# A change to a kernel

A Trainium2 kernel in raw Bass. Each change is traced through the code before it is run; then its result is given, and at the end why.

## The inputs

From the reference program:

~~~python
D_MODEL = 1024
BATCH = 1
SEQ = 256
DEPTH = 2
N_CONV_LAYERS = DEPTH // 2
N_ATTN_LAYERS = DEPTH - N_CONV_LAYERS
N_HEADS = 8
HEAD_DIM = D_MODEL // (2 * N_HEADS)
V_HEAD_DIM = 2 * HEAD_DIM
CONV_WIDTH = 31
FFN_CONV_WIDTH = 3
D_FF = ((8 * D_MODEL // 3 + 255) // 256) * 256
N_BUCKETS = 32
MAX_DISTANCE = 128
MAX_EXACT = N_BUCKETS // 2
Q_BLOCK = 128
EPS = 1e-6
N_MIXERS = 2
CHUNK = 64
RMS_EPS = 1e-6
RWKV_HEAD = 64
RWKV_HEADS = D_MODEL // RWKV_HEAD
DECAY_LORA = max(32, int(round(1.8 * D_MODEL ** 0.5 / 32)) * 32)
A_LORA = max(32, int(round(1.8 * D_MODEL ** 0.5 / 32)) * 32)
GATE_LORA = max(32, int(round(0.6 * D_MODEL ** 0.8 / 32)) * 32)
GN_EPS = 64e-5
N_SHIFT_MIX = 6
SGU_BLOCK = 128
D_SGU = D_MODEL
SGU_GROUPS = 8
SGU_GROUP_DIM = D_SGU // SGU_GROUPS
LN_EPS = 1e-5
D_FF_2 = -(-8 * D_MODEL // (3 * 256)) * 256
N_A = (DEPTH + 1) // N_MIXERS + (0 if N_MIXERS == 2 else 0)
N_B = DEPTH // N_MIXERS
_drawn_inputs = setup_inputs
def setup_inputs(seed=0):
    out = dict(first_inputs(seed))
    for name, value in second_inputs(seed + 1).items():
        if name != "x":
            out[name + "_2"] = value
    return out
def setup_inputs(seed=0):
    import zlib
    import numpy as np
    out = dict(_drawn_inputs(seed))
    spreads = {}
    factors = {'cm_b1': 2.966, 'rwkv_gn_b_2': 3.584, 'sgu_b_in_2': 4.847, 'sgu_ln_b_2': 8.0}
    for name, (base, spread) in spreads.items():
        noise = np.random.default_rng([zlib.crc32(name.encode()), seed]).standard_normal(out[name].shape)
        drawn = base * np.exp(spread * noise) if base else spread * noise
        out[name] = __import__('jax').numpy.asarray(drawn.astype(out[name].dtype))
    for name, factor in factors.items():
        out[name] = (out[name] * factor).astype(out[name].dtype)
    return out
~~~

## The kernel

This version passes the check below. Parts that the changes do not touch are left out, as marked.

~~~python
from contextlib import ExitStack
import math
import numpy as np
import concourse.bass as bass
from concourse import mybir
F32 = mybir.dt.float32
F32R = mybir.dt.float32r
ALU = mybir.AluOpType
ACT = mybir.ActivationFunctionType
AX_X = mybir.AxisListType.X
ds = bass.ds
P = 128
D = 1024
T = 256
DC = D // P
DFF = 2816
FC = DFF // P
# ... lines 18 to 36 left out
PHASES = [
    ("conv_up", 16, KT), ("conv_down", 8, KT), ("ffn0_up", 2 * FC, KT), ("ffn0_down", 16, KT_DOWN),
    ("att_v", 8, KT), ("att_k", 8, KT), ("att_q", 8, KT), ("att_out", 8, KT),
    ("ffn1_up", 2 * FC, KT), ("ffn1_down", 16, KT_DOWN),
    ("rw_r", 8, KT), ("rw_k", 8, KT), ("rw_v", 8, KT), ("rw_out", 8, KT),
    ("glu0_up", 2 * FC, KT), ("glu0_down", 16, KT_DOWN),
    ("sgu_v", 8, KT), ("sgu_u", 8, KT), ("sgu_out", 8, KT),
    ("glu1_up", 2 * FC, KT), ("glu1_down", 16, KT_DOWN),
]
NAMES = [n for n, _, _ in PHASES]
START, COUNT, TILES, OWN = {}, {}, {}, {}
# ... lines 48 to 59 left out
for _n, _per, _slots in (("conv_up", 4, 4), ("conv_down", 6, 3), ("ffn0_up", 1, 1), ("ffn0_down", 8, 4),
# ... lines 61 to 66 left out
def riders(name, i, r):
# ... lines 68 to 72 left out
    return [x for x in found if not isinstance(i, int) or x[0] < MODS]
SLOT_USERS = [m % SLOTS for m in range(MOD_START)]
for _n in RIDES:
    for _i in range(COUNT[_n] // SLOTS):
        SLOT_USERS += [s for r in range(SLOTS) for _, s, _ in riders(_n, _i, r)]
# ... lines 78 to 92 left out
CONSTS = [("ident", P), ("ones", P), ("eps", 3), ("heads", P), ("before", P), ("upto", P)] + [(f"level{n}", P) for n in range(7)] \
# ... lines 94 to 99 left out
NCONST = _at
EARLY = CCOL["heads"]
def constants():
# ... lines 103 to 107 left out
    put("ones", np.ones((P, P)))
# ... lines 109 to 119 left out
    put("whole_row", (np.arange(15)[None, :] == 7) * np.ones((P, 1)))
    put("future", np.repeat((np.arange(384)[None, :] < 127) * -1e30, 8, axis=0))
    return out
def program(nc, w8, w11, wmod, par, con, xin, relb, crow, lora_in, lora_out, sgu_ws, sgu_bs, out):
    scratch = nc.dram_tensor("rel_bias_rows", (HEADS, 384), F32, kind="Internal").ap()
    with ExitStack() as ctx:
        used = {}
        def S(name):
            if name not in used:
                used[name] = ctx.enter_context(nc.semaphore(name))
            return used[name]
        base = nc.sbuf_base + (-nc.sbuf_base) % 32
        top = [base]
# ... lines 133 to 145 left out
        con_sb = fixed("con_sb", [P, NCONST])
# ... lines 147 to 165 left out
        OH = at(2, "OH", [P, DC, T], F32R)
        OL = at(3, "OL", [P, DC, T], F32R)
        tmp = at(4, "tmp", [P, 4, 2, T])
        GH = at(5, "GH", [P, FC, T], F32R)
        GL = at(5, "GL", [P, FC, T], F32R, plus=4 * FC * T)
# ... lines 171 to 232 left out
        PS = [ctx.enter_context(nc.psum_tensor(f"ps{n}", [P, 512], F32)) for n in range(8)]
# ... lines 234 to 238 left out
        def const(name, width=P):
            return con_sb[:, CCOL[name]:CCOL[name] + width]
        eps, ln_eps, gn_eps = (con_sb[:, CCOL["eps"] + n:CCOL["eps"] + n + 1] for n in range(3))
        ident, ones, heads_ones = const("ident"), const("ones"), const("heads")
# ... lines 243 to 246 left out
        mod_done = S("mod_done")
# ... lines 248 to 250 left out
        for name in ("conv_up", "conv_down", "ffn0_up", "att_v", "att_q", "att_out", "ffn1_up", "rw_r", "rw_k",
                     "rw_v", "rw_out", "glu0_up", "sgu_v", "sgu_out", "glu1_up"):
# ... lines 253 to 255 left out
        UP = ["ffn0_up", "ffn1_up", "glu0_up", "glu1_up"]
        for k, name in enumerate(("ffn0_down", "ffn1_down", "glu0_down", "glu1_down")):
# ... lines 258 to 273 left out
        def wait(eng, sem, value):
            if isinstance(value, int) and value <= 0:
                return
            eng.wait_ge(sem, value)
        def bodies(eng, name, body, peel_first=False, peel_last=False):
            n = COUNT[name] // SLOTS
            a, b = int(peel_first), n - int(peel_last)
# ... lines 281 to 310 left out
        def _(sp):
            sp.dma_start(cond[:], crow.to_broadcast([P, D])).then_inc(S("c_landed"), 16)
            def load_mod(m, s, slots):
                wait(sp, mod_done, slot_free(m, s) if isinstance(m, int) else m - (slots - 1))
                sp.dma_start(modraw[:, s], wmod[ds(m, 1)].rearrange("a p n -> p (a n)")).then_inc(mod_landed[s], 16)
            def load_unit(name, i, r):
                kt = TILES[name]
                src = w8 if kt == KT else w11
                wait(sp, lo_made, START[name] - 3 + r + 4 * i)
                sp.dma_start(raw[:, r, 0:kt * P], src[ds(OWN[name] + 4 * i + r, 1)].rearrange("a p n -> p (a n)")
                             ).then_inc(raw_landed[r], 16)
            def load_riders(name, i, r):
                for m, s, _ in riders(name, i, r):
                    load_mod(m, s, RIDES[name][2])
            def distance_biases():
# ... lines 326 to 328 left out
                sp.wait_ge(mod_done, 96)
                skewed = bass.AP(tensor=scratch.tensor, offset=0, ap=[[1, P], [384, HEADS], [1, T]])
                sp.dma_start(biasrev[:], skewed).then_inc(S("bias_landed"), 16)
            def lora_weights():
                sp.wait_ge(evac_done, START["rw_r"])
# ... lines 334 to 340 left out
            after_four = {"att_q": distance_biases, "rw_r": lora_weights,
                          "sgu_v": gating_weights}
            sp.dma_start(X[:], xin.rearrange("p (c t) -> p c t", c=DC)).then_inc(x_landed, 16)
            for m in range(MOD_START):
                load_mod(m, m % SLOTS, SLOTS)
                if m == 0:
                    sp.dma_start(con_sb[:, 0:EARLY], con[:, 0:EARLY]).then_inc(con_landed, 16)
                if m == 1:
                    sp.dma_start(par_sb[:], par).then_inc(par_landed, 16)
            for r in range(LEAD):
                load_unit("conv_up", 0, r)
            def body(name, i):
                for r in range(SLOTS):
                    if r >= LEAD or name != "conv_up" or not isinstance(i, int):
                        load_unit(name, i, r)
                    if r == SLOTS - 1:
                        rides = name, i, 0
                    elif isinstance(i, int) and i == 0:
                        before = NAMES[max(NAMES.index(name) - 1, 0)]
                        rides = before, COUNT[before] // SLOTS - 1, r + 1
                    else:
                        rides = name, i - 1, r + 1
                    if rides[0] != name or r == SLOTS - 1 or not isinstance(i, int) or i:
                        load_riders(*rides)
            for name in NAMES:
                if name == "conv_down":
                    sp.dma_start(con_sb[:, EARLY:NCONST], con[:, EARLY:NCONST]).then_inc(S("rest_landed"), 16)
                    sp.dma_start(small[0:32, 16:24], relb).then_inc(S("rest_landed"), 16)
                if name in after_four:
                    body(name, 0)
                    after_four[name]()
                    body(name, 1)
                else:
                    bodies(sp, name, lambda i, last: body(name, i), peel_first=True)
            for c in range(DC):
                wait_x(sp, 7, c)
                sp.dma_start(out[:, c * T:(c + 1) * T], X[:, c]).then_inc(S("stored"), 16)
# ... lines 378 to 383 stand in the diff
                wait(pe, S("cv_ready"), c - 1)
                for j in range(PE_TAPS):
                    ins = pe.matmul(PS[5 + 2 * q][:, 0:T], diags[:, q, j],
                                    upad[:].rearrange("p c t -> p (c t)")[:, ds((PAD + T) * c + j, T)],
                                    start=(j == 0), stop=(j == PE_TAPS - 1))
                ins.then_inc(S("taps_done"), 1)
# ... lines 390 to 396 stand in the diff
                    for r in range(SLOTS):
                        u = start + 4 * i + r
                        k0 = kt * (r % 2) if down else 0
                        bank = PS[r - r % 2 if down else r]
                        pe.wait_ge(lo_made, u + 1)
                        if not (fresh and isinstance(i, int) and i == 0):
                            wait(pe, evac_done, u - 3)
                        elif r == 0:
                            pe.wait_ge(evac_done, start)
                        for k in range(kt):
                            if r == 0 or (down and r == 1):
                                pe.wait_ge(S("hidden_split") if down else operand_ready, ready_at[name] + k0 + k + 1)
                            w = slice(k * P, (k + 1) * P)
                            first = k == 0 and (not down or r % 2 == 0)
                            final = k == kt - 1 and (not down or r % 2 == 1)
# ... lines 412 to 423 stand in the diff
            def norm(n):
                sum_chunks(S("xsq_ready"), DC * n, SQ, T, S("xstat_done"))
            def first_layer(name, n):
                def between(i, r):
                    if isinstance(i, int) and i == 0 and r == 1:
                        pe.wait_ge(S("sq_added"), squares_added(n, True) + DC - 2)
                        pe.matmul(STAT[:, T:2 * T], ones, Y[:, 0], start=True, stop=False)
# ... lines 431 to 462 stand in the diff
                for g in range(count):
                    wait(pe, copied, g - len(banks) + 1)
                    for q in range(4):
                        ins = pe.transpose(PS[banks[g % len(banks)]][:, q * P:(q + 1) * P], src(g, q), ident)
                    ins.then_inc(done, 1)
            pe.wait_ge(evac_done, START["att_k"])
            transposes(4, lambda g, q: V[:, 4 * (g % 2) + q, (g // 2) * P:(g // 2 + 1) * P], (4, 5, 6, 7),
                       S("vt_copied"), S("vt_done"))
            layer("att_q", PH, PL)
            pe.wait_ge(evac_done, START["att_out"])
            pe.wait_ge(S("vt_copied"), 4)
            pe.matmul(PS[5][:, 0:2], ones, small[:, 2:4], start=True, stop=True).then_inc(S("lam_sum"), 1)
            NA = 2 * HEADS
            def scores(n):
                h, qb = n // 2, n % 2
                nk = P * (qb + 1)
                wait(pe, S("att_scaled"), n - 1)
                for c in range(2):
                    rows = slice(HEAD_DIM * c, HEAD_DIM * (c + 1))
                    ins = pe.matmul(PS[2 * (n % 2) + c][:, 0:nk], Q[rows, h, qb * P:(qb + 1) * P], K[rows, h, 0:nk],
                                    start=True, stop=True)
                ins.then_inc(S("att_scores"), 1)
            scores(0)
            for n in range(NA + 2):
                if n + 1 < NA:
                    scores(n + 1)
                if 1 <= n <= NA:
                    m = n - 1
                    pe.wait_ge(S("att_probs"), m + 1)
                    if m == 1:
                        pe.wait_ge(S("lam_ready"), 1)
                    wait(pe, S("aT_copied"), m - 1)
                    for kb in range(m % 2 + 1):
                        ins = pe.transpose(PS[4 + m % 2][:, kb * P:(kb + 1) * P], aa[:, m % 2, kb * P:(kb + 1) * P], ident)
                    ins.then_inc(S("aT_done"), 1)
                if n >= 2:
                    m = n - 2
                    pe.wait_ge(S("aT_copied"), m + 1)
                    wait(pe, S("o_copied"), m - 1)
                    for kb in range(m % 2 + 1):
                        ins = pe.matmul(PS[6 + m % 2][:, 0:P], VT[:, kb, (m // 2) * P:(m // 2 + 1) * P],
                                        aT[:, m % 2, kb * P:(kb + 1) * P], start=(kb == 0), stop=(kb == m % 2))
                    ins.then_inc(S("pv_done"), 1)
            for c in range(HEADS):
                pe.wait_ge(S("osq_ready"), c + 1)
# ... lines 508 to 524 stand in the diff
                                                       (2 * LORA + P, P, 3, 0)]):
                src = min(j, 2)
                for k in range(DC):
                    pe.wait_ge(S("xs_ready"), 3 * k + src + 1)
                    ins = pe.matmul(PS[bank][p0:p0 + width, 0:T], l1[:, k, c0:c0 + width], xs[src][:, k],
# ... lines 530 to 536 stand in the diff
                if b == 0:
                    ins = pe.matmul(bank[:, 0:T], l2[0:LORA, 0, c * P:(c + 1) * P], root[0:LORA, 0], start=True, stop=True)
                elif b == 1:
                    ins = pe.matmul(bank[:, 0:T], l2[LORA:P, 0, c * P:(c + 1) * P], root[LORA:P, 0], start=True, stop=True)
                else:
                    pe.matmul(bank[:, 0:T], l2[:, 1, c * P:(c + 1) * P], root[:, 1], start=True, stop=False)
                    ins = pe.matmul(bank[:, 0:T], l2[:, 2, c * P:(c + 1) * P], inv[:, 0], start=False, stop=True)
                ins.then_inc(S("lora2_done"), 1)
            layer("rw_k", RH2, RL2)
            pe_groups = [slice(2 * g, 2 * g + 2) for g in range(4)]
            def half_sums(dst, src, c):
                w = CCOL["half_row"] + 14 - 2 * c
                return pe.matmul(dst, con_sb[:, w:w + RH], src, start=(c == 0), stop=(c == DC - 1))
            def spread_halves(dst, head_rows, rows, c):
                return pe.matmul(dst, head_rows[:, c * P:(c + 1) * P], rows, start=True, stop=True)
            def kk_squares(i, r):
                k = 4 * i + r
                if 1 <= k < 5:
                    pe.wait_ge(S("lora2_used"), 3 * DC)
                    pe.wait_ge(S("kksq_ready"), k)
                    for c in (2 * k - 2, 2 * k - 1):
                        ins = half_sums(PS[4][0:RH, 0:T], BON[:, c], c)
                    if k == 4:
                        ins.then_inc(S("kkstat_done"), 1)
                if 6 <= k:
                    pe.wait_ge(S("kkinv_ready"), 1)
                    pe.wait_ge(S("head_rows_made"), 1)
                    for c in range(4 * (k - 6), 4 * (k - 6) + 4):
                        wait(pe, S("kk_ready"), c - 2)
                        spread_halves(PS[5 + c % 3][:, 0:T], head_rows_k, inv[0:RH, 0], c).then_inc(S("kk_spread"), 1)
            layer("rw_v", OH, OL, kk_squares, peel_first=True)
            pe.wait_ge(evac_done, START["rw_out"])
            def rw_src(g, q):
                if g < 4:
                    return V_[:, 4 * (g % 2) + q, (g // 2) * P:(g // 2 + 1) * P]
                return (Bt_ if g < 6 else Kt_)[:, 4 * (g % 2) + q, 0:P]
            def turn(g):
                wait(pe, S("rwt_copied"), g - 3)
                for q in range(4):
                    ins = pe.transpose(PS[g % 4][:, q * P:(q + 1) * P], rw_src(g, q), ident)
# ... lines 577 to 582 stand in the diff
                pe.matmul(PS[4 + g][:, :], heads_ones, BON[:, pe_groups[g]].rearrange("p c t -> p (c t)"),
                          start=True, stop=True).then_inc(S("bpsum_done"), 1)
            pe.wait_ge(S("rw_tilde"), 1)
            for g in range(4, 8):
                turn(g)
            pe.wait_ge(S("rwt_copied"), 8)
            def start_inverse(tb):
                for b in range(4):
                    n = 4 * tb + b
                    rows = slice(RN * (b % 2), RN * (b % 2 + 1))
                    if b < 2:
                        wait(pe, S("x_copied"), 24 * tb)
                    wait(pe, S("at_made"), n - 1)
                    for q in range(4):
                        c = 4 * (b // 2) + q
# ... lines 598 to 605 stand in the diff
                    wait(pe, S("t0_copied"), n - 1)
                    for q in range(4):
                        ins = pe.transpose(PS[2 + b % 2][:, q * P:(q + 1) * P], TT[tb][:, b, q], ident)
                    ins.then_inc(S("t0_done"), 1)
            def x_part(tb, step):
                n, b = 24 * tb + step, step % 4
                pe.wait_ge(S("ml_made"), n + 1)
                if step < 4:
                    pe.wait_ge(S("t0_copied"), 4 * tb + b + 1)
                else:
                    pe.wait_ge(S("t_added"), n - 3)
                wait(pe, S("x_copied"), n - 1)
                for q in range(4):
                    ins = pe.matmul(PS[b % 2][:, q * P:(q + 1) * P], ML[:, b % 2, q], Tm[:, b, q], start=True, stop=True)
                ins.then_inc(S("x_done"), 1)
            def tx_part(tb, step):
                n, b, w = 24 * tb + step, step % 4, 2 << (step // 4)
                pe.wait_ge(S("x_copied"), n + 1)
                wait(pe, S("t_added"), n - 1)
                if step < 4:
                    pe.wait_ge(S("t0_copied"), 4 * tb + 4)
                for q in range(4):
                    x, tt = Xs[:, b % 2, q], TT[tb][:, b, q]
                    dst = [PS[2 + b % 2][:, 256 * h + q * RN:256 * h + (q + 1) * RN].rearrange("p (m w) -> p m w", w=w)
                           for h in range(2)]
                    if step < 20:
                        pe.matmul(dst[0], tt, x.rearrange("p (m two w) -> p m two w", two=2, w=w)[:, :, 0],
                                  start=True, stop=True)
                    ins = pe.matmul(dst[1], x, tt.rearrange("p (m two w) -> p m two w", two=2, w=w)[:, :, 1],
                                    start=True, stop=True)
                ins.then_inc(S("tx_done"), 1)
            def inverse_step(tb, step):
                x_part(tb, step)
                if step:
                    tx_part(tb, step - 1)
            def head(b, q):
                return 8 * (b // 2) + b % 2 + 2 * q
            def rows_of(b):
# ... lines 644 to 681 left out
                for q in range(4):
                    v = VR[:, tb, head(b, q) * RN:(head(b, q) + 1) * RN]
                    dst = PS[p][rows, q * P:(q + 1) * P]
                    pe.matmul(dst, Us[:, b % 2, q * RN:(q + 1) * RN], apb[:, b % 2, q], start=True, stop=False)
                    ins = pe.matmul(dst, v, apk[:, b % 2, q, P:2 * P], start=False, stop=(tb == 0))
                    if tb:
                        ins = pe.matmul(dst, SZ[:, head(b, q)], AR[:, 4 * (b // 2) + q, 1, 1], start=False, stop=True)
                ins.then_inc(S("yc_done"), 1)
                if tb == 0:
                    for q in range(4):
                        hd = slice(head(b, q) * RN, (head(b, q) + 1) * RN)
                        dst = PS[p + 1][rows, q * RN:(q + 1) * RN]
                        pe.matmul(dst, Btok[:, 0, hd], Us[:, b % 2, q * RN:(q + 1) * RN], start=True, stop=False)
                        ins = pe.matmul(dst, Btok[:, 1, hd], VR[:, 0, hd], start=False, stop=True)
                    ins.then_inc(S("state_done"), 1)
            part = {"gram": gram, "z": z_part, "u": u_part, "y": y_part}
            start_inverse(0)
            for step in range(24):
                inverse_step(0, step)
            tx_part(0, 23)
            start_inverse(1)
            pe.wait_ge(S("bon_ready"), 4)
            for step in range(24):
                inverse_step(1, step)
                if step % 6 in BESIDE:
                    part[BESIDE[step % 6]](0, step // 6)
            tx_part(1, 23)
            for what, b in SECOND_BLOCK:
                part[what](1, b)
            pe.wait_ge(S("yc_copied"), 8)
            for g in range(4):
                pe.matmul(PS[g][:, :], heads_ones, Yc[:, 2 * g:2 * g + 2].rearrange("p c t -> p (c t)"),
                          start=True, stop=True).then_inc(S("gnsum_done"), 1)
            for c in range(DC):
# ... lines 716 to 729 stand in the diff
            def gate_sums(i, r):
                if 4 * i + r == 0:
                    pe.wait_ge(evac_done, START["sgu_u"])
                    for c in range(DC):
                        ins = pe.matmul(STAT[:, 0:T], ones, Vs_[:, c], start=(c == 0), stop=(c == DC - 1))
                    ins.then_inc(S("sv_sum"), 1)
                if 4 * i + r == 3:
                    pe.wait_ge(S("ws_copied"), 2)
                    for c in range(DC):
                        pe.wait_ge(S("svsq_ready"), c + 1)
# ... lines 740 to 748 stand in the diff
                wait(pe, S("sgu_used"), g - 1)
# ... lines 750 to 758 stand in the diff
                u = START[name] + 4 * i + r + LEAD
                s = (r + LEAD) % SLOTS
                act.wait_ge(raw_landed[s], 16 * (START[name] // 4 + (r + LEAD) // SLOTS + 1) + 16 * i)
                wait(act, mm_done, u - 3)
                act.activation(hi[:, s, 0:kt * P], raw[:, s, 0:kt * P], ACT.Copy).then_inc(hi_made, 1)
            def layer(name, evacuate, peel_first=False):
                start, kt, nxt = START[name], TILES[name], next_tiles(name)
                def body(i, last):
                    for r in range(SLOTS):
                        if not (last and r >= LEAD):
                            weights_hi(name, i, r, kt)
                        elif nxt:
                            weights_hi(name, i, r, nxt)
                        evacuate(i, r, start + 4 * i + r)
                bodies(act, name, body, peel_first=peel_first or start == 0, peel_last=(nxt != kt or start == 0))
            def copy_out(dst, func=ACT.Copy, b=None):
                def evacuate(i, r, u):
                    act.wait_ge(mm_done, u + 1)
                    c = 4 * i + r
                    o = dst[:].rearrange("p c t -> p (c t)")[:, ds(T * c, T)]
                    if b is None:
                        ins = act.activation(o, PS[r][:, 0:T], func)
                    else:
                        ins = act.activation(o, PS[r][:, 0:T], func, bias=par_sb[:, ds(COL[b[0]] + b[1] + c, 1)])
                    ins.then_inc(evac_done, 1)
                return evacuate
            flatY, flatSQ = (x[:].rearrange("p c t -> p (c t)") for x in (Y, SQ))
            def with_square(down, biased=False):
                act.preload_act_table(ACT.Sqrt)
                def evacuate(i, r, u):
                    if down and r % 2 == 0:
                        return
                    act.wait_ge(mm_done, u + 1)
# ... lines 792 to 804 left out
            def scaled_hi(n, gain):
                for c in range(DC):
                    wait_x(act, n - 1, c)
                    act.activation(OH[:, c], X[:, c], ACT.Copy, scale=gain(c)).then_inc(S("oh_ready"), 1)
# ... lines 809 to 819 left out
            def norm(n, shifts=()):
                if n:
                    x_root(n)
                for dst, shift, base in shifts:
                    for c in range(DC):
                        act.wait_ge(S("ht_ready"), base + c + 1)
# ... lines 826 to 832 left out
            def conv_ffn_up(name, l):
# ... lines 834 to 846 left out
                layer(name, evacuate, peel_first=(l == 0))
            def glu_up(name, n):
                def evacuate(i, r, u):
                    q = r // 2
                    pair = pair0[name] + 2 * i + q
                    if r % 2:
                        if isinstance(i, int) and i == 0 and r == 1:
# ... lines 854 to 857 left out
                layer(name, evacuate, peel_first=True)
# ... lines 859 to 873 left out
            norm(0, [(OH, 0, 0)])
            def conv_up(i, r, u):
                if r % 2:
# ... lines 877 to 881 left out
                    if not (isinstance(i, int) and c == DC - 1):
# ... lines 883 to 889 left out
            for c in range(DC):
# ... lines 891 to 893 left out
                act.activation(OH[:, c], Y[:, c], ACT.Copy).then_inc(S("oh_ready"), 1)
            layer("conv_down", with_square(False, True))
            residual(0)
            norm(1, [(OH, 24, DC)])
            conv_ffn_up("ffn0_up", 0)
            layer("ffn0_down", with_square(True))
# ... lines 900 to 904 left out
            layer("att_v", values_root, peel_first=True)
# ... lines 906 to 911 left out
            layer("att_k", queries_hi, peel_first=True)
# ... lines 913 to 933 left out
                if n >= 2:
                    m = n - 2
                    act.wait_ge(S("pv_done"), m + 1)
                    act.activation(O[:, m // 2, (m % 2) * P:(m % 2 + 1) * P], PS[6 + m % 2][:, 0:P], ACT.Copy
                                   ).then_inc(S("o_copied"), 1)
                    if m % 2:
                        act.wait_ge(S("o_copied"), m + 1)
                        act.activation(SQ[:, m // 2], O[:, m // 2], ACT.Square).then_inc(S("osq_ready"), 1)
            take_root(root[0:HEADS, 0], PS[0][0:HEADS, 0:T], 1 / P, eps[0:HEADS], S("ostat_done"), 1, S("oroot_ready"))
            for c in range(DC):
                act.wait_ge(S("o_normed"), c + 1)
                act.activation(OH[:, c], O[:, c], ACT.Copy).then_inc(S("oh_ready"), 1)
            layer("att_out", with_square(False))
            residual(2)
            norm(3, [(OH, 48 + 24, 3 * DC)])
            conv_ffn_up("ffn1_up", 1)
            layer("ffn1_down", with_square(True))
            residual(3)
            norm(4)
            def mixed_hi(n, dst):
                for c in range(DC):
                    act.wait_ge(S("xt_ready"), DC * n + c + 1)
                    act.activation(dst[:, c], xt[:, c % 4], ACT.Copy).then_inc(S("xh_ready"), 1)
            mixed_hi(0, OH)
            layer("rw_r", copy_out(R_))
            mixed_hi(1, RH2)
            mixed_hi(2, OH)
            act.wait_ge(S("lora1_done"), 1)
            act.activation(root[0:LORA, 0], PS[0][0:LORA, 0:T], ACT.Tanh).then_inc(S("lora1_used"), 1)
            act.wait_ge(S("lora1_done"), 2)
            act.activation(root[LORA:P, 0], PS[1][LORA:P, 0:T], ACT.Copy).then_inc(S("lora1_used"), 1)
            act.wait_ge(S("lora1_done"), 3)
            act.activation(root[:, 1], PS[2][:, 0:T], ACT.Sigmoid).then_inc(S("lora1_used"), 1)
# ... lines 967 to 973 stand in the diff
                    ins = act.activation(W_[:, c], src, ACT.Sigmoid, bias=col("w0", c))
                elif b == 1:
                    ins = act.activation(A_[:, c], src, ACT.Sigmoid, bias=col("a0", c))
                else:
                    ins = act.activation(G_[:, c], src, ACT.Copy)
                ins.then_inc(S("lora2_used"), 1)
            def decays(i, r, u):
                copy_out(K_)(i, r, u)
                act.wait_ge(S("cum_ready"), 1)
                js = 2 * (4 * i + r), 2 * (4 * i + r) + 1
                for j in js:
                    act.activation(E1[:, j], cum[:, j], ACT.Exp, scale=-KAPPA, bias=mid[:, 0, j:j + 1]
                                   ).then_inc(S("e1_ready"), 1)
                for j in js:
                    act.wait_ge(S("e1_ready"), j + 1)
                    act.activation(E2[:, j], cum[:, j], ACT.Exp, scale=KAPPA, bias=mid[:, 1, j:j + 1]
                                   ).then_inc(S("e2_ready"), 1)
            def key_norms(i, r, u):
                copy_out(V_)(i, r, u)
                k = 4 * i + r
                act.activation(Kt_[:, k], A_[:, k], ACT.Identity, scale=col("k_a", k), bias=mid_ka[:, k:k + 1]
                               ).then_inc(S("key_scale"), 1)
                if k < 4:
                    act.wait_ge(S("kk_raw"), 2 * k + 2)
                    act.activation(BON[:, 2 * k:2 * k + 2], KK[:, 2 * k:2 * k + 2], ACT.Square).then_inc(S("kksq_ready"), 1)
                if k == 5:
                    act.wait_ge(S("kkstat_done"), 1)
                    act.activation(root[0:RH, 0], PS[4][0:RH, 0:T], ACT.Sqrt).then_inc(S("kkroot_ready"), 1)
            act.preload_act_table(ACT.Exp)
            layer("rw_k", decays, peel_first=True)
            act.preload_act_table(ACT.Sqrt)
            layer("rw_v", key_norms, peel_first=True)
            act.wait_ge(S("bp_ready"), DC)
# ... lines 1007 to 1056 left out
            for c in range(DC):
                act.wait_ge(S("yg_ready"), c + 1)
                act.activation(OH[:, c], Yc[:, c], ACT.Copy).then_inc(S("oh_ready"), 1)
            layer("rw_out", with_square(False))
# ... lines 1061 to 1063 left out
            layer("glu0_down", with_square(True))
# ... lines 1065 to 1077 left out
            layer("sgu_v", gating_out, peel_first=True)
# ... lines 1079 to 1091 left out
            layer("sgu_u", gate_norm, peel_first=True)
# ... lines 1093 to 1096 left out
            for c in range(DC):
                act.wait_ge(S("us_ready"), c + 1)
                act.activation(OH[:, c], Us_[:, c], ACT.Copy).then_inc(S("oh_ready"), 1)
            layer("sgu_out", with_square(False))
# ... lines 1101 to 1103 left out
            layer("glu1_down", with_square(True))
            residual(7)
        @block.vector
        def _(dve):
            chain = Chain(dve, S("dve_chain"))
            stt = dve.scalar_tensor_tensor
            def weights_lo(name, i, r, kt):
# ... lines 1111 to 1113 left out
                dve.tensor_tensor(lo[:, s, 0:kt * P], raw[:, s, 0:kt * P], hi[:, s, 0:kt * P].bitcast(F32), ALU.subtract
                                  ).then_inc(lo_made, 1)
            def mod_unit(m, s, landed):
                dve.wait_ge(mod_landed[s], 16 * landed)
                stt(out=modraw[:, s], in0=modraw[:, s], scalar=1.0, in1=cond[:], op0=ALU.mult, op1=ALU.mult,
                    accum_out=mod_sums[:, ds(m, 1)]).then_inc(mod_done, 1)
            def layer(name, evacuate=None, peel_all=False, peel_first=False):
                start, kt, nxt = START[name], TILES[name], next_tiles(name)
                def body(i, last):
                    for r in range(SLOTS):
                        if not (last and r >= LEAD):
                            weights_lo(name, i, r, kt)
                        elif nxt:
                            weights_lo(name, i, r, nxt)
                        if evacuate:
                            evacuate(i, r, start + 4 * i + r)
                        for m, s, landed in riders(name, i, r):
                            mod_unit(m, s, landed)
                if peel_all:
                    for i in range(COUNT[name] // SLOTS):
                        body(i, i == COUNT[name] // SLOTS - 1)
                else:
                    bodies(dve, name, body, peel_first=peel_first, peel_last=(nxt != kt))
# ... lines 1137 to 1153 left out
            def scaled_lo(c, gain):
                oh_count[0] += 1
                dve.wait_ge(S("oh_ready"), oh_count[0])
                stt(out=OL[:, c], in0=X[:, c], scalar=gain(c), in1=OH[:, c].bitcast(F32), op0=ALU.mult, op1=ALU.subtract
# ... lines 1158 to 1183 left out
            def modulation(first, count, done):
                dve.wait_ge(mod_done, done)
                chain.link(dve.tensor_tensor(mods[:, first:first + count], mod_sums[:, first:first + count],
                                             cols("mod_b", first, count), ALU.add))
            def scale_gain(n, which):
                l, k = divmod(n, 2)
                chain.link(stt(out=ngain[:, n], in0=mods[:, 48 * l + 8 + 24 * k:48 * l + 16 + 24 * k], scalar=1.0,
                               in1=cols("norm_g", which, DC), op0=ALU.add, op1=ALU.mult))
            def gate_gain(n, which):
                l, k = divmod(n, 2)
# ... lines 1194 to 1217 left out
            for c in range(DC):
                low_part(HT, OH, OL, c, 0)
# ... lines 1220 to 1254 left out
            for c in range(DC):
                stt(out=cv[:, c], in0=cv[:, c], scalar=col("cm_ln_g", c), in1=inv[:, 0], op0=ALU.mult, op1=ALU.mult
                    ).then_inc(S("cv_scaled"), 1)
                if c >= 3:
                    low_part(Y, OH, OL, c - 3)
            for c in range(DC - 3, DC):
                low_part(Y, OH, OL, c)
            layer("conv_down", peel_all=True)
# ... lines 1263 to 1266 left out
            norm(1, [(own_gain(ngain, 1), OH, OL, 24)])
            dve.wait_ge(S("rows_done"), 1)
            dve.tensor_tensor(xt[0:HEADS].rearrange("p a t -> p (a t)")[:, 0:384], PS[6][0:HEADS, 0:384],
                              con_sb[0:HEADS, CCOL["future"]:CCOL["future"] + 384], ALU.add).then_inc(S("bias_rows"), 1)
# ... lines 1271 to 1275 left out
            def conv_ffn_up(name, l):
# ... lines 1277 to 1291 left out
                layer(name, evacuate, peel_first=(l == 0))
            def glu_up(name, n):
                def evacuate(i, r, u):
# ... lines 1295 to 1297 left out
                    if isinstance(i, int) and i == 0 and r == 1:
# ... lines 1299 to 1305 left out
                layer(name, evacuate, peel_first=True)
            conv_ffn_up("ffn0_up", 0)
            layer("ffn0_down")
# ... lines 1309 to 1379 left out
            for c in range(DC + 2):
# ... lines 1381 to 1384 left out
                if c >= 2:
                    low_part(O, OH, OL, c - 2)
            layer("att_out")
            residual(2, own_gain(rgain, 2))
            norm(3, [(own_gain(ngain, 3), OH, OL, 48 + 24)])
            conv_ffn_up("ffn1_up", 1)
            layer("ffn1_down")
# ... lines 1392 to 1396 left out
            def mixed_operand(j, n, h, l):
                for c in range(DC + 2):
                    if c < DC:
                        dve.wait_ge(S("xx_ready"), c + 1)
                        dve.wait_ge(operand_ready, ready_at["rw_r"] + DC * n + c - 3)
# ... lines 1402 to 1409 left out
            mixed_operand(0, 0, OH, OL)
            layer("rw_r", low_rank_inputs, peel_all=True)
            mixed_operand(1, 1, RH2, RL2)
            dve.wait_ge(mm_done, START["rw_k"])
            mixed_operand(2, 2, OH, OL)
            dve.wait_ge(S("lora2_used"), 3 * DC)
            chain.link(dve.memset(cum[:, :, 0:1], 0.0))
            for j in range(2 * DC):
                chain.add(dve.tensor_tensor_scan(cum[:, j, 1:P + 1], ones, W_[:, j // 2, (j % 2) * P:(j % 2 + 1) * P], 0.0,
# ... lines 1419 to 1430 left out
                dve.tensor_tensor(KK[:, c], PS[5 + c % 3][:, 0:T], KK[:, c], ALU.mult).then_inc(S("kk_ready"), 1)
# ... lines 1432 to 1452 left out
            dve.wait_ge(evac_done, START["rw_out"])
# ... lines 1454 to 1469 left out
            def start_inverse(tb):
# ... lines 1471 to 1475 left out
                for b in range(4):
                    dve.wait_ge(S("tt_part"), 4 * tb + b + 1)
                    dve.tensor_tensor(TT[tb][:, b], TT[tb][:, b], over_heads(ident), ALU.add).then_inc(S("tt0_made"), 1)
# ... lines 1479 to 1486 left out
            both = con_sb[:, CCOL["before"]:CCOL["before"] + 2 * P].unsqueeze(1).to_broadcast([P, 2, 2 * P])
# ... lines 1488 to 1533 left out
            for c in range(DC + 1):
# ... lines 1535 to 1541 left out
                if c >= 1:
                    low_part(Yc, OH, OL, c - 1)
            layer("rw_out")
            residual(4, par_gain("norm_g2", DC), par_gain("norm_g2", 2 * DC))
            glu_up("glu0_up", 5)
            layer("glu0_down")
# ... lines 1548 to 1581 left out
            for g in range(DC):
# ... lines 1583 to 1588 left out
                if g:
                    low_part(Us_, OH, OL, g - 1)
            low_part(Us_, OH, OL, DC - 1)
            layer("sgu_out")
            residual(6, par_gain("norm_g2", 5 * DC), par_gain("norm_g2", 6 * DC))
            glu_up("glu1_up", 7)
            layer("glu1_down")
            residual(7, par_gain("norm_g2", 7 * DC))
        @block.gpsimd
        def _(pool):
# ... lines 1599 to 1611 left out
            flatH, flatL = (x[:].rearrange("p c t -> p (c t)") for x in (GH, GL))
# ... lines 1613 to 1688 left out
def kernel(**inputs):
# ... lines 1690 to 1724 left out
    arrays = {
        "w8": w8, "w11": w11, "wmod": wmod,
        "par": np.concatenate([given[n] for n, _ in PARAMS], 1),
# ... lines 1728 to 1747 left out
~~~

## The check

Each version is built for the chip and then run in the instruction-level simulator with its race detector on. The run must end, and the outputs must be finite and agree with the reference within bounds. A version can fail by a data race, a semaphore race, a deadlock, NaN or inf, wrong values, a read of memory that it has not written, or a refusal by the build. The simulator fills memory that was never written with NaN and refuses most reads of bytes that still belong to an earlier tile.

## Change 1, to the kernel above

~~~diff
--- before.py
+++ after.py
@@ -378,6 +378,9 @@
             sp.wait_ge(S("stored"), 16 * DC)
         @block.tensor
         def _(pe):
+            def keep_busy(n, bank, width=T):
+                for _ in range(n):
+                    pe.matmul(PS[bank][:, 0:width], ones, con_sb[:, 0:width], start=True, stop=True)
             def early_taps(c, q):
                 pe.wait_ge(S("diags_made"), c + 1)
                 pe.wait_ge(evac_done, 2 * c + 2)
@@ -390,7 +393,7 @@
             def between_conv_units(i, r):
                 if r % 2 == 0 and not (isinstance(i, int) and 2 * i + r // 2 == 0):
                     early_taps(2 * i + (r // 2 - 1), (r // 2 + 1) % 2)
-            def layer(name, oh, ol, between=None, peel_first=False, fresh=False):
+            def layer(name, oh, ol, between=None, peel_first=False, fresh=False, beside=0):
                 kt, start = TILES[name], START[name]
                 down = kt == KT_DOWN
                 def body(i, last):
@@ -412,12 +415,16 @@
                             pe.matmul(bank[:, 0:T], lo[:, r, w], oh[:, k0 + k], start=first, stop=False)
                             pe.matmul(bank[:, 0:T], hi[:, r, w], ol[:, k0 + k], start=False, stop=False)
                             ins = pe.matmul(bank[:, 0:T], hi[:, r, w], oh[:, k0 + k], start=False, stop=final)
+                            if beside and isinstance(i, int) and i == 0 and r == 0 and k < kt - 1:
+                                keep_busy(1, 7, beside)
                         ins.then_inc(mm_done, 1)
                         if between:
                             between(i, r)
                 bodies(pe, name, body, peel_first=(start == 0) or peel_first)
             def sum_chunks(ready, base, src, columns, done):
                 for c in range(DC):
+                    if base and c:
+                        keep_busy(1, 7)
                     pe.wait_ge(ready, base + c + 1)
                     ins = pe.matmul(STAT[:, columns:columns + T], ones, src[:, c], start=(c == 0), stop=(c == DC - 1))
                 ins.then_inc(done, 1)
@@ -431,32 +438,40 @@
                         pe.wait_ge(S("xsq_ready"), DC * (n + 1))
                         pe.matmul(STAT[:, T:2 * T], ones, Y[:, DC - 1], start=False, stop=True
                                   ).then_inc(S("xstat_done"), 1)
-                layer(name, OH, OL, between, peel_first=True, fresh=True)
-            def out_layer(name, oh, ol, n):
+                layer(name, OH, OL, between, peel_first=True, fresh=True, beside=T)
+            def out_layer(name, oh, ol, n, then):
                 layer(name, oh, ol)
                 pe.wait_ge(S("sq_added"), squares_added(n, False) + DC - 2)
                 pe.matmul(STAT[:, 0:T], ones, SQ[:, 0], start=True, stop=False)
                 pe.wait_ge(S("ysq_ready"), DC * (n + 1))
                 pe.matmul(STAT[:, 0:T], ones, SQ[:, DC - 1], start=False, stop=True).then_inc(S("ystat_done"), 1)
+                keep_busy(then, 7)
             pe.wait_ge(con_landed, 16)
             norm(0)
+            pe.wait_ge(mod_done, 11)
+            keep_busy(14, 7)
             layer("conv_up", OH, OL, between_conv_units)
+            keep_busy(5, 6)
             early_taps(DC - 1, 1)
             for c in range(DC):
                 pe.wait_ge(S("cv_ready"), c + 1)
                 ins = pe.matmul(STAT[:, 0:T], ones, cv[:, c], start=(c == 0), stop=(c == DC - 1))
             ins.then_inc(S("cv_sum"), 1)
+            keep_busy(2, 0)
             for c in range(DC):
                 pe.wait_ge(S("cvsq_ready"), c + 1)
                 ins = pe.matmul(PS[6][:, 0:T], ones, SQ[:, c], start=(c == 0), stop=(c == DC - 1))
             ins.then_inc(S("cv_var"), 1)
-            out_layer("conv_down", OH, OL, 0)
+            keep_busy(9, 0)
+            out_layer("conv_down", OH, OL, 0, 0)
             pe.wait_ge(S("rest_landed"), 32)
             pe.matmul(PS[6][0:HEADS, 0:384], small[0:32, 16:24], con_sb[0:32, CCOL["bucket"]:CCOL["bucket"] + 384],
                       start=True, stop=True).then_inc(S("rows_done"), 1)
+            keep_busy(15, 7)
             norm(1)
-            layer("ffn0_up", OH, OL)
-            out_layer("ffn0_down", GH, GL, 1)
+            keep_busy(8, 7)
+            layer("ffn0_up", OH, OL, peel_first=True, beside=P)
+            out_layer("ffn0_down", GH, GL, 1, 19)
             first_layer("att_v", 2)
             layer("att_k", OH, OL)
             def transposes(count, src, banks, copied, done):
@@ -508,17 +523,20 @@
                 w = CCOL["whole_row"] + 7 - c
                 ins = pe.matmul(PS[0][0:HEADS, 0:T], con_sb[:, w:w + HEADS], SQ[:, c], start=(c == 0), stop=(c == HEADS - 1))
             ins.then_inc(S("ostat_done"), 1)
+            keep_busy(4, 7)
             pe.wait_ge(S("oinv_ready"), 1)
             for c in range(HEADS):
                 wait(pe, S("o_normed"), c - 2)
                 pe.matmul(PS[1 + c % 3][:, 0:T], ident[0:HEADS, c:c + 1].to_broadcast([HEADS, P]), inv[0:HEADS, 0],
                           start=True, stop=True).then_inc(S("o_spread"), 1)
-            out_layer("att_out", OH, OL, 2)
+            out_layer("att_out", OH, OL, 2, 8)
             norm(3)
-            layer("ffn1_up", OH, OL)
-            out_layer("ffn1_down", GH, GL, 3)
+            keep_busy(8, 7)
+            layer("ffn1_up", OH, OL, peel_first=True, beside=P)
+            out_layer("ffn1_down", GH, GL, 3, 8)
             norm(4)
-            layer("rw_r", OH, OL)
+            keep_busy(18, 7)
+            layer("rw_r", OH, OL, peel_first=True, beside=P)
             pe.wait_ge(S("lora_landed"), 32)
             pe.wait_ge(evac_done, START["rw_k"])
             for j, (c0, width, bank, p0) in enumerate([(0, LORA, 0, 0), (LORA, LORA, 1, LORA), (2 * LORA, P, 2, 0),
@@ -530,7 +548,7 @@
                                     start=(k == 0), stop=(k == DC - 1))
                 ins.then_inc(S("lora1_done"), 1)
             for j in range(3 * DC):
-                b, c = divmod(j, DC)
+                c, b = divmod(j, 3)
                 bank = PS[4 + j % 4]
                 pe.wait_ge(S("lora1_used"), [1, 2, 4][b])
                 wait(pe, S("lora2_used"), j - 3)
@@ -577,6 +595,7 @@
                 ins.then_inc(S("rwt_done"), 1)
             for g in range(4):
                 turn(g)
+            keep_busy(16, 7)
             pe.wait_ge(S("kk_ready"), DC)
             for g in range(4):
                 pe.wait_ge(S("bp_ready"), 2 * g + 2)
@@ -598,8 +617,11 @@
                         ins = pe.matmul(PS[b % 2][:, q * P:(q + 1) * P], Bt_[rows, c, tb * P:(tb + 1) * P],
                                         AR[rows, c, tb, 0], start=True, stop=True)
                     ins.then_inc(S("at_done"), 1)
+                keep_busy(3, 2 + 4 * (1 - tb))
                 for b in range(4):
                     n = 4 * tb + b
+                    if b:
+                        keep_busy(1, 6 - 4 * tb if b < 2 else 7)
                     pe.wait_ge(S("tt0_made"), n + 1)
                     if b < 2:
                         wait(pe, S("t_added"), 24 * tb)
@@ -716,14 +738,15 @@
                 pe.wait_ge(S("gnsq_ready"), c // 2 + 1)
                 ins = half_sums(PS[4][0:RH, 0:T], GQ[:, c], c)
             ins.then_inc(S("gnvar_done"), 1)
+            keep_busy(5, 7)
             pe.wait_ge(S("gninv_ready"), 1)
             pe.wait_ge(S("head_rows_made"), 2)
             for c in range(DC):
                 wait(pe, S("gn_scaled"), c - 2)
                 spread_halves(PS[5 + c % 3][:, 0:T], head_rows_y, inv[0:RH, 0], c).then_inc(S("gn_spread"), 1)
-            out_layer("rw_out", OH, OL, 4)
+            out_layer("rw_out", OH, OL, 4, 12)
             first_layer("glu0_up", 5)
-            out_layer("glu0_down", GH, GL, 5)
+            out_layer("glu0_down", GH, GL, 5, 12)
             first_layer("sgu_v", 6)
             pe.wait_ge(S("sgu_landed"), 32)
             transposes(2, lambda g, q: wsr[:, 4 * g + q], (6, 7), S("ws_copied"), S("ws_done"))
@@ -740,9 +763,11 @@
                         ins = pe.matmul(PS[6][:, 0:T], ones, SQ[:, c], start=(c == 0), stop=(c == DC - 1))
                     ins.then_inc(S("sv_var"), 1)
             layer("sgu_u", OH, OL, gate_sums, peel_first=True)
+            keep_busy(8, 0)
             pe.wait_ge(S("vn_ready"), DC)
             transposes(4, lambda g, q: Vs_[:, 4 * (g % 2) + q, (g // 2) * P:(g // 2 + 1) * P], (4, 5, 6, 7),
                        S("vnt_copied"), S("vnt_done"))
+            keep_busy(4, 0)
             pe.wait_ge(S("vnt_copied"), 4)
             pe.wait_ge(S("wsT_ready"), 1)
             for g in range(DC):
@@ -750,9 +775,9 @@
                 for n in range(2):
                     ins = pe.matmul(PS[6 + g % 2][:, n * P:(n + 1) * P], VNT[:, n, g], wsT[:, g], start=True, stop=True)
                 ins.then_inc(S("spatial_done"), 1)
-            out_layer("sgu_out", OH, OL, 6)
+            out_layer("sgu_out", OH, OL, 6, 12)
             first_layer("glu1_up", 7)
-            out_layer("glu1_down", GH, GL, 7)
+            out_layer("glu1_down", GH, GL, 7, 0)
         @block.scalar
         def _(act):
             def weights_hi(name, i, r, kt):
@@ -967,7 +992,7 @@
             act.wait_ge(S("lora1_done"), 4)
             act.activation(inv[:, 0], PS[3][:, 0:T], ACT.Sigmoid).then_inc(S("lora1_used"), 1)
             for j in range(3 * DC):
-                b, c = divmod(j, DC)
+                c, b = divmod(j, 3)
                 act.wait_ge(S("lora2_done"), j + 1)
                 src = PS[4 + j % 4][:, 0:T]
                 if b == 0:
~~~

### Trace

1. Hunks, in order.
- `keep_busy(n, bank, width)`: fp32 matmuls of `ones` by `con_sb[:, 0:width]` into `PS[bank][:, 0:width]`, with no semaphore.
- `layer` gains `beside`: bank 7 between the k steps of unit 0.
- `sum_chunks`: one bank 7 matmul before each later chunk when `base` is nonzero.
- `first_layer` and `out_layer`: bank 7, by `beside=T` and `then`.
- Conv part: a wait `mod_done >= 11`, then banks 7, 6, 0, 0, 7.
- ffn0, ffn1, norm(4), rw_r: bank 7, with peeled first trips.
- Attention tail: 4 into bank 7.
- `lora2` loops on PE and ACT: `b, c = divmod(j, DC)` becomes `c, b = divmod(j, 3)`.
- After `turn(0..3)`: 16 into bank 7, before the `kk_ready` wait.
- `start_inverse`: bank 6 or 2, then 6/2 or 7.
- After `gnvar_done`: 5 into bank 7.
- Around `sgu_u` and its transposes: bank 0, twice.

2. Operands of `keep_busy`. `CONSTS` begins ident (128), ones (128), eps (3), so columns 0 to 255 are ident and ones, and `EARLY = CCOL["heads"]` is 259. `con_sb[:, 0:EARLY]` is loaded under `con_landed`, and PE waits `con_landed, 16` before `norm(0)`. Width 256 of fp32 is half a bank. The output is in PSUM. Operands are legal and written.

3. Does an added matmul break an open accumulation group? By the Trainium skill's PSUM page, a start clears the has_written bits of its own bank only. The layers accumulate in banks 0 to 3 (`PS[r]`), while `beside` goes to bank 7. In `sum_chunks` the open group is in STAT, whose binding is left out. If STAT is not bank 7, the group is intact.

4. `pe.wait_ge(mod_done, 11)`. SP loads `MOD_START` modulation rows at the start and DVE increments `mod_done` per row. The norm(0) scale and shift need 16 columns of `mods`, so 11 comes before conv_up needs PE. No cycle is visible.

5. Conv banks. `early_taps(7, 1)` waits `evac_done` 2*7+2 = 16, all of conv_up, so banks 0 to 3 are drained before `keep_busy(2, 0)`. Bank 6 is hit before its first printed use, by cv_var. `keep_busy(9, 0)` precedes conv_down on the same PE queue. Bank 7 held taps, and PE waits `cv_ready` up to 8 before touching it again. The 15 matmuls after `rows_done` use bank 7 while DVE reads bank 6. Closed.

6. Attention. Bank 7 held the PV result for odd m, last m = 15. ACT copies it with `o_copied`, waits `o_copied, m + 1` = 16, then increments `osq_ready`. PE waits `osq_ready` up to 8 before `ostat_done` and the four matmuls. Closed by `act.wait_ge(S("o_copied"), m + 1)`.

7. `lora2` reorder. j=0: c=0, b=0, bank 4; j=1: b=1, bank 5; j=2: b=2, bank 6, waiting `lora1_used` 4. j=12: c=4, b=0, bank 4, waiting `lora2_used` 9, so the read for j=8 in bank 4 is over. j=23: c=7, b=2, bank 7. ACT uses the same divmod. All four `lora1_used` increments come before ACT's loop, so there is no deadlock. Row halves 0-63 and 64-127 write different banks when adjacent. The printed users, DVE's scan and PE's `kk_squares`, wait for all 24. Pool's lines are left out. What is printed stays consistent.

8. The 16 matmuls into bank 7 after `turn(3)`. Who used bank 7 last? In `rw_v`, `kk_squares` at k=6 and k=7 writes `spread_halves(PS[5 + c % 3][:, 0:T], ...)` for c = 0..3 and 4..7. c=0: bank 5; c=1: 6; c=2: 7; c=3: 5; c=4: 6; c=5: 7; c=6: 5; c=7: 6. DVE reads each by `dve.tensor_tensor(KK[:, c], PS[5 + c % 3][:, 0:T], KK[:, c], ALU.mult).then_inc(S("kk_ready"), 1)`. PE's guard is `wait(pe, S("kk_ready"), c - 2)`; its last value, at c=7, is 5, which proves the reads of c = 0..4. The read of c=5, in bank 7, needs `kk_ready` 6.

9. Does anything else between c=7 and `keep_busy(16, 7)` supply that order? PE waits `evac_done, START["rw_out"]`. The last increment is ACT's `copy_out(V_)` of unit 7, which waits only for `mm_done` of that unit. `ins.then_inc(mm_done, 1)` stands before `between(i, r)`, so this increment can come before spread c=4 is even issued. The rest of `key_norms` at k=7 has no wait on `kk_ready`, and `weights_hi` ahead of it waits for a load tied to an earlier `lo_made`, not to the KK products. `turn(g)` waits `rwt_copied` g-3: at most 0 for g = 0..3, so no wait. Then come the 16 matmuls, and only after them `pe.wait_ge(S("kk_ready"), DC)`. That wait formerly stood ahead of the first write to banks 4 to 7.

10. So PE writes `PS[7][:, 0:256]` while DVE's read of `PS[7][:, 0:256]` for c=5 is ordered by nothing. The 16 transposes take time but are no semaphore. The skill's PSUM page says a PE write and a VectorE read of the same bank and quadrant at once is a collision; a late reader would also get the filler's numbers. This is a missing order on every schedule, though whether the two overlap is a matter of timing.

11. `start_inverse(0)`: 3 into bank 6, then 6 at b=1 and 7 at b=2, 3. Banks 4 to 7 had `bpsum` products. PE's `bon_ready, 4` wait stands after the whole first inverse. Before it PE has `rw_tilde` and `rwt_copied` 8; whether they follow the bpsum reads depends on left-out lines. A second suspect, open.

12. `keep_busy(8, 0)` after `sgu_u`. Unit 4 of sgu_u is in bank 0. Unit 7 waits `evac_done` u-3, which is START+4, proving units 0..3 only. No wait on unit 4's evacuation stands between. Only the weight pipeline could order it: with LEAD = 3 the hi part of unit 7 is made before unit 4 is evacuated; with LEAD = 2, after. LEAD is left out. A further suspect of the same kind.

13. `keep_busy(5, 7)` follows `yc_copied` 8, and bank 7 in `rw_out`'s tail follows use of the whole normalised operand, which needed the gn reads. `sgu_out` likewise follows the bank 7 spatial reads. These close.

14. Weighing. Operands, accumulation groups and the reorder hold as far as printed. The first certain fault is bank 7 after `turn(3)`: PE's write against DVE's c=5 read, with `kk_ready` proven only to 5. Steps 11 and 12 may add more of the same kind later. The forecast is a data race on PSUM.

Verdict before the run: it fails with a data race (chance of passing: 6 in 100).

### Result

The version failed with a data race.

~~~text
PsumBankConflict: PSUM bank conflict (core 0): PE WRITE(ps7) and the earlier DVE READ(ps7) both use PSUM bank 7, partitions 0-31, and nothing orders them: the earlier instruction is DVE instruction #1081 and engine PE is only synchronized with DVE instructions through #1080.
Prior Instruction I-12330 : DVE TensorTensor wait:S[kk_spread]>=6 out=[dt.float32@KK_108_set+1280:[[2048, 128], [1, 256]]] in=[dt.float32@ps7_set:[[512, 128], [1, 256]], dt.float32@KK_108_set+1280:[[2048, 128], [1, 256]]] op=AluOpType.mult  update:S[kk_ready]++1
Current Instruction I-4532 :  PE Matmult out=[dt.float32@ps7_set:[[512, 128], [1, 256]]] in=[dt.float32@con_sb_54_set:[[2352, 128], [1, 256]], dt.float32@con_sb_54_set+128:[[2352, 128], [1, 128]]] start_tensor_calc=True stop_tensor_calc=True tile_size=(128, 128) tile_position=(0, 0) 
~~~

## Trying a fix

Steps 8 to 10 found it: DVE #1081, with `kk_spread` >= 6, is the c=5 read of ps7; PE knows #1080, `kk_ready` 5. `kk_ready` 6 is needed before the filler. Step 12's bank 0 and `start_inverse`'s fillers (step 11, and bank 2 before `t_added`) get the same cure.

~~~diff
--- before.py
+++ after.py
@@ -596,4 +596,5 @@
             for g in range(4):
                 turn(g)
+            pe.wait_ge(S("kk_ready"), 6)
             keep_busy(16, 7)
             pe.wait_ge(S("kk_ready"), DC)
@@ -618,9 +619,11 @@
                                         AR[rows, c, tb, 0], start=True, stop=True)
                     ins.then_inc(S("at_done"), 1)
-                keep_busy(3, 2 + 4 * (1 - tb))
+                wait(pe, S("t_added"), 24 * tb)
+                keep_busy(3, 2)
                 for b in range(4):
                     n = 4 * tb + b
+                    wait(pe, S("t0_copied"), n - 1)
                     if b:
-                        keep_busy(1, 6 - 4 * tb if b < 2 else 7)
+                        keep_busy(1, 2 + b % 2)
                     pe.wait_ge(S("tt0_made"), n + 1)
                     if b < 2:
@@ -764,4 +767,5 @@
                     ins.then_inc(S("sv_var"), 1)
             layer("sgu_u", OH, OL, gate_sums, peel_first=True)
+            pe.wait_ge(evac_done, START["sgu_u"] + 5)
             keep_busy(8, 0)
             pe.wait_ge(S("vn_ready"), DC)
~~~

`kk_ready` 6 proves the last bank 7 read. In `start_inverse`, banks 2 and 3 are free by `rwt_copied` 8 or `t_added` 24, then by `t0_copied` n - 1; `evac_done` START + 5 frees bank 0. Each wait counts work already issued, so a deadlock is unlikely. The main risk is a hidden second fault, such as a left-out Pool line that counts `lora2_used` in the old order. Chance of passing: 77 in 100.

The patched version passed the check.

The run confirms that the patched version is ordered; it was not run on a chip. The `kk_ready` 6 wait cures the fault and keeps all 16 fillers, which now start only after the c = 5 product. The other edits rested on left-out lines and were tested only together, so their need is unproven. The `evac_done` wait may add more order than needed, and the `start_inverse` fillers change banks.

## Why change 1 failed

The rule comes from the message and the Trainium skill's PSUM page: a TensorE write and a VectorE read in one bank and quadrant need a semaphore between them. Before the change, `pe.wait_ge(S("kk_ready"), DC)` stood ahead of the first write to banks 4 to 7 after `rw_v`. If the two overlap on a chip, that page gives a collision error and wrong data; no chip run of this kernel shows it.

The trace in hindsight. The forecast was right. Steps 8 and 9 decided it, and they hold.

Step 4 rests on unseen modulation calls, step 3 on the unseen binding of STAT, and step 7 on unseen Pool lines. The patched version keeps all three parts of the change and passed.

Step 11 treats only tb = 0. At tb = 1 the filler also wrote bank 2 ahead of `wait(pe, S("t_added"), 24 * tb)`, with 22 the last value proven by that semaphore; left-out DVE lines decide it. The patched version moves the fillers to banks 2 and 3 behind waits, so neither doubt was tested by itself.

Step 12 left LEAD open, but the printed `if not (last and r >= LEAD)` switches to the next layer's tiles at the right unit only if LEAD equals SLOTS - LEAD, that is 2 with four slots. By the step's own argument the hi part of unit 7 then comes after the evacuation of unit 4, and the added `evac_done` wait would be redundant. The definition of LEAD and the waits in `weights_lo` are not printed, so this remains an inference; the run does not settle it.

To carry over. When filler matmuls are inserted ahead of an existing wait, find the last access by another engine to the target PSUM bank and quadrants, and check that what PE has already waited for proves it, directly or through a chain of waits on other engines. A rotating guard such as `c - 2` does not by itself prove the last reads after the loop.
